# A change to a kernel

A Trainium2 kernel in raw Bass. Each change is traced through the code before it is run; then its result is given, and at the end why.

## The inputs

From the reference program:

~~~python
D_MODEL = 1024
BATCH = 1
SEQ = 512
DEPTH = 2
DEC_BATCH = 1
DEC_SEQ = 32
PAST_LEN = 1024
CHUNK = 64
N_EVEN = (DEPTH + 1) // 2
N_ODD = DEPTH // 2
EPS = 1e-6
A_CHUNK = 128
A_WIDTH = D_MODEL // 2
A_HEADS = 4
A_GROUP = A_WIDTH // A_HEADS
B_HEAD_DIM = 64
B_Q_HEADS = (D_MODEL // 2) // B_HEAD_DIM
B_KV_HEADS = 2
B_GROUPS = B_Q_HEADS // B_KV_HEADS
B_WINDOW = 128
B_WIN_CHUNKS = B_WINDOW // CHUNK
B_QW = B_Q_HEADS * B_HEAD_DIM
B_KW = B_KV_HEADS * B_HEAD_DIM
ROPE_DIMS = B_HEAD_DIM // 4
ROPE_THETA = 500000.0
AB_IN = 2 * A_WIDTH + B_QW + 2 * B_KW
AB_OUT = A_WIDTH + B_QW
C_WINDOWS = (2, 4, 8, 16)
C_GROUPS = len(C_WINDOWS)
C_GROUP = D_MODEL // C_GROUPS
C_HIST = max(C_WINDOWS) - 1
D_FF = -(-8 * D_MODEL // (3 * 256)) * 256
kernel_name = 'hybrid_streaming_encoder_step'
_drawn_inputs = setup_inputs
def setup_inputs(seed: int = 0) -> dict:
    key = jax.random.key(seed)
    ks = jax.random.split(key, 18)
    f32 = jnp.float32
    nrm = lambda k, shape, s: jax.random.normal(k, shape, f32) * s
    return {
        'x_prompt': nrm(ks[0], (BATCH, SEQ, D_MODEL), 1.0),
        'x_sample': nrm(ks[1], (DEC_BATCH, DEC_SEQ, D_MODEL), 1.0),
        'cache_b_k': nrm(ks[2], (N_EVEN, DEC_BATCH, B_WINDOW, B_KV_HEADS, B_HEAD_DIM), 1.0),
        'cache_b_v': nrm(ks[3], (N_EVEN, DEC_BATCH, B_WINDOW, B_KV_HEADS, B_HEAD_DIM), 1.0),
        'state_c_pool': nrm(ks[4], (N_ODD, DEC_BATCH, C_HIST, D_MODEL), 1.0),
        'norm_g': 1.0 + nrm(ks[5], (DEPTH, 4, D_MODEL), 0.05),
        'ab_w_in': nrm(ks[6], (N_EVEN, D_MODEL, AB_IN), D_MODEL ** -0.5),
        'a_ln_g': 1.0 + nrm(ks[7], (N_EVEN, A_WIDTH), 0.05),
        'a_ln_b': nrm(ks[8], (N_EVEN, A_WIDTH), 0.02),
        'a_ws': nrm(ks[9], (N_EVEN, A_HEADS, A_CHUNK, A_CHUNK), A_CHUNK ** -0.5),
        'a_bs': 1.0 + nrm(ks[10], (N_EVEN, A_HEADS, A_CHUNK), 0.05),
        'b_sinks': nrm(ks[11], (N_EVEN, B_Q_HEADS), 0.5),
        'ab_w_out': nrm(ks[12], (N_EVEN, AB_OUT, D_MODEL), AB_OUT ** -0.5),
        'c_w': nrm(ks[13], (N_ODD, C_GROUPS, C_GROUP, C_GROUP), C_GROUP ** -0.5),
        'c_scale': 1.0 + nrm(ks[14], (N_ODD, D_MODEL), 0.05),
        'ffn_w_in': nrm(ks[15], (DEPTH, D_MODEL, 2 * D_FF), D_MODEL ** -0.5),
        'ffn_w_out': nrm(ks[16], (DEPTH, D_FF, D_MODEL), D_FF ** -0.5),
    }
def setup_inputs(seed=0):
    import zlib
    import numpy as np
    out = dict(_drawn_inputs(seed))
    spreads = {}
    factors = {'a_ln_b': 2.956, 'b_sinks': 8.0}
    for name, (base, spread) in spreads.items():
        noise = np.random.default_rng([zlib.crc32(name.encode()), seed]).standard_normal(out[name].shape)
        drawn = base * np.exp(spread * noise) if base else spread * noise
        out[name] = __import__('jax').numpy.asarray(drawn.astype(out[name].dtype))
    for name, factor in factors.items():
        out[name] = (out[name] * factor).astype(out[name].dtype)
    return out
~~~

## The kernel

This version passes the check below. Parts that the changes do not touch are left out, as marked.

~~~python
from contextlib import ExitStack
import concourse.bass as bass
import numpy as np
from concourse import mybir
F32 = mybir.dt.float32
F32R = mybir.dt.float32r
ACT = mybir.ActivationFunctionType
ALU = mybir.AluOpType
AX = mybir.AxisListType
P = 128
D = 1024
KC = D // P
SEQ, DEC, PAST = 512, 32, 1024
TOK = SEQ + DEC
HALF = TOK // 2
DFF = 2816
FC = DFF // P
CHUNK = 64
NCH = SEQ // CHUNK
HD = 64
AW = 512
AH = 4
NQ, NKV = 8, 2
ROPE, THETA = 16, 500000.0
WIN = 128
HIST = 15
POOLS = (2, 4, 8, 16)
EPS = 1e-6
MASKED = -1e30
SCALE = HD ** -0.5
# ... lines 31 to 34 left out
POOL_OUT = [(t0 + (HIST if t0 else 0), t0 + n) for t0, n in POOL_TILES]
TAIL, TAIL_SEQ = POOL_TILES[-1][1], SEQ - POOL_TILES[-1][0]
TAIL_OUT = TOK - POOL_OUT[-1][0]
POOL_AT = 512 - POOL_OUT[-1][0]
# ... lines 39 to 41 left out
OUT_STEPS = [(d, None) for d in range(4)] + [(d, b) for b in range(2) for d in range(4, KC)]
OUT_BANKS = (2, 4, 0)
NORM_POST = (1, 4, 6, 9)
Z_BEFORE = (0, len(OUT_STEPS), len(OUT_STEPS) + KC, len(OUT_STEPS) + 3 * KC)
# ... lines 46 to 68 stand in the diff
    return 3 if U_OUT <= m < U_FI[0] else 1
def loaded(m):
    return 16 * sum(unit_dmas(j) for j in range(m % NRAW, m + 1, NRAW))
# ... lines 72 to 97 left out
def build(nc, x_prompt, x_sample, cache_k, cache_v, state, norm_g, ab_w_in, ln_g, ln_b, a_ws, a_bs, b_sinks,
          ab_w_out, c_w, c_scale, ffn_w_in, ffn_w_out, constants,
          y_p, y_s, bk_p, bv_p, cp_p, bk_s, bv_s, cp_s, av_s):
    with ExitStack() as ctx:
        def sb(name, shape, dt=F32, scope=ctx):
            return scope.enter_context(nc.sbuf_tensor(name, shape, dt))
        def sem(name):
            return ctx.enter_context(nc.semaphore(name))
        ps = ctx.enter_context(nc.psum_tensor("ps", [P, 8 * 512], F32))
        def flat(b, c0, n, p=P):
            return ps[0:p, b * 512 + c0:b * 512 + c0 + n]
        def pair(b):
# ... lines 110 to 115 stand in the diff
        xhi = sb("xhi", [P, KC, TOK], F32R)
        with ExitStack() as used:
            xlo = sb("xlo", [P, KC, TOK], F32R, used)
        z = sb("z", [P, KC, TOK])
        raw = sb("raw", [P, NRAW, UNIT])
        whi = sb("whi", [P, NSPLIT, UNIT], F32R)
        wlo = sb("wlo", [P, NSPLIT, UNIT], F32R)
        r_post = sb("r_post", [P, TOK])
        r_pre = sb("r_pre", [P, TOK])
        acc_post = sb("acc_post", [P, TOK])
        acc_pre = sb("acc_pre", [P, TOK])
        tmp = sb("tmp", [P, 2, TOK])
        tmp2 = sb("tmp2", [P, 2, TOK])
# ... lines 129 to 136 left out
        def gain(layer, j, k):
            c = (layer * 4 + j) * KC + k
            return gains[:, c:c + 1]
        def scale_c(k):
            return gains[:, 64 + k:65 + k]
# ... lines 142 to 183 left out
        with ExitStack() as pool_scope:
            h_tok = sb("h_tok", [P, NT, D], F32, pool_scope)
            z_pool = sb("z_pool", [P, KC, TOK], F32, pool_scope)
# ... lines 187 to 194 left out
        w_loaded = [sem(f"w_loaded{i}") for i in range(NRAW)]
        w_hi, w_lo, w_used = sem("w_hi"), sem("w_lo"), sem("w_used")
# ... lines 197 to 199 left out
        sinks_loaded, kc_loaded, vc_loaded = sem("sinks_loaded"), sem("kc_loaded"), sem("vc_loaded")
        hist_loaded, band_loaded = sem("hist_loaded"), sem("band_loaded")
        set_up, set_sample, set_stats, set_gaps = sem("set_up"), sem("set_sample"), sem("set_stats"), sem("set_gaps")
        gains_turned, gains_ready = sem("gains_turned"), sem("gains_ready")
        x_turned, h_first, x_squared = sem("x_turned"), sem("h_first"), sem("x_squared")
        ws_turned, wm_ready, kc_turned, kc_ready = sem("ws_turned"), sem("wm_ready"), sem("kc_turned"), sem("kc_ready")
# ... lines 206 to 212 stand in the diff
        v_evacuated, rope_swapped, rope_sined, rope_cosined = sem("v_evacuated"), sem("rope_swapped"), sem("rope_sined"), sem("rope_cosined")
        rope_done, k_s_ready, k_turned, k_out_ready = sem("rope_done"), sem("k_s_ready"), sem("k_turned"), sem("k_out_ready")
        gate_done, gate_biased, sinks_ready = sem("gate_done"), sem("gate_biased"), sem("sinks_ready")
        scored, s_masked, topped, peaked = sem("scored"), sem("s_masked"), sem("topped"), sem("peaked")
        shifted, sink_shifted, exp_done, summed = sem("shifted"), sem("sink_shifted"), sem("exp_done"), sem("summed")
        den_ready, rden_ready, p_ready = sem("den_ready"), sem("rden_ready"), sem("p_ready")
        p_turned, p_t_ready, pv_done, att_hi, att_lo = sem("p_turned"), sem("p_t_ready"), sem("pv_done"), sem("att_hi"), sem("att_lo")
        u_evacuated, u_gelu, ya_ready, ya_hi, ya_lo = sem("u_evacuated"), sem("u_gelu"), sem("ya_ready"), sem("ya_hi"), sem("ya_lo")
        v_ready, rope_scaled = sem("v_ready"), sem("rope_scaled")
# ... lines 222 to 228 stand in the diff
            return n + 1 if n < 5 else n
        block = ctx.enter_context(nc.Block())
        @block.sync
        def _(sp):
# ... lines 233 to 237 left out
            def tiles(m, n=UNIT):
                return raw[:, m % NRAW, 0:n]
# ... lines 240 to 254 left out
            for t in range(4):
                m = U_IN + 6 + t
                raw_free(m)
                for g in range(NKV):
                    c = qo + (4 * g + t) * HD
                    sp.dma_start(tiles(m).rearrange("p (k g n) -> p k g n", k=KC, g=NKV)[:, :, g, :],
                                 rows[:, :, c:c + HD]).then_inc(w_loaded[m % NRAW], 16)
            for t in range(4):
                m = U_IN + 10 + t
# ... lines 264 to 271 stand in the diff
                sp.dma_start(dst[:, 0:4, :], out_rows[0:AW, cols].rearrange("(k p) n -> p k n", p=P))\
                    .then_inc(w_loaded[m % NRAW], 16)
                for g in range(NKV):
                    r = AW + g * 4 * HD
                    sp.dma_start(dst[g * HD:(g + 1) * HD, 4:8, :],
                                 out_rows[r:r + 4 * HD, cols].rearrange("(t d) n -> d t n", t=4))\
                        .then_inc(w_loaded[m % NRAW], 16)
            def load_ffn(layer):
# ... lines 280 to 290 left out
                with sp.Fori(0, KC // 2) as i:
                    for j in range(8):
                        m = base + j
                        sp.wait_ge(w_lo, i * 8 + (m - NRAW + 1))
                        a, b = PIECES[j % 4]
                        col = i * (2 * P) + (j // 4) * P
# ... lines 297 to 307 stand in the diff
                    sp.wait_ge(y_ready_act, t // 2 + 1)
                else:
                    sp.wait_ge(y_ready_dve, t // 2 + 1)
                dst = y_p[0, t0:t0 + n, :] if t0 < SEQ else y_s[0]
                sp.dma_start(dst, y_tok[0:n, t, :]).then_inc(y_stored, 16)
            sp.wait_ge(y_stored, 16 * NT)
        @block.tensor
        def _(pe):
# ... lines 316 to 332 left out
            def spread_half(n, b):
                pe.wait_ge(rstd_ready, n + 1)
                for t, w in enumerate((P, P, HALF - 2 * P)):
                    lhs, rhs = rstd[:, 3 * b + t:3 * b + t + 1].broadcast_to([P, P]), ident[:, P - w:P]
                    mm = pe.matmul(flat(6, P + t * P, w), lhs, rhs, start=True, stop=True)
                mm.then_inc(rstd_spread, 1)
# ... lines 339 to 468 left out
            def weigh_values(c):
# ... lines 470 to 479 left out
                for g in range(NKV):
                    cols = slice(g * HD, (g + 1) * HD)
# ... lines 482 to 498 left out
            for i in range(NCH + 3):
# ... lines 500 to 503 left out
                if 1 <= i <= NCH + 1:
                    turn_probs(i - 1)
# ... lines 506 to 512 stand in the diff
                for n, k in enumerate((4, 5, 6, 7, 0, 1, 2, 3)):
                    if e == 0 and n == 0:
                        pe.wait_ge(att_lo, NCH + 1)
                    if e == 0 and k < 4:
                        pe.wait_ge(ya_lo, k + 1)
                    if b is None:
# ... lines 519 to 525 stand in the diff
                if e == 9:
                    spread_half(1, 0)
            def ffn_layer(layer, n_post):
                base = U_FI[layer]
# ... lines 530 to 576 left out
            for k in range(KC):
# ... lines 578 to 582 left out
                for t, (c, w) in enumerate(POOL_TILES):
                    mm = pe.matmul(flat(2 * (k % 3), t * P, P, w), h[:, k, c:c + w], gain_diag[:, k, :],
                                   start=True, stop=True)
                mm.then_inc(h_turned, 1)
# ... lines 587 to 596 stand in the diff
                    pe.wait_ge(band_loaded, 64)
                    pe.wait_ge(band_dve, 1)
                    pe.wait_ge(band_act, 1)
                if n >= 2:
                    pe.wait_ge(x_lo, X_POOL + n - 1)
                for t, (a, b) in enumerate(POOL_OUT):
                    w = P if t < NT - 1 else TAIL + HIST
                    mm = pe.matmul(flat(bank, POOL_AT + a, b - a), h_tok[0:w, t, cols], band_r[t][0:w, g, :],
# ... lines 605 to 641 stand in the diff
                if k == 0:
                    pe.wait_ge(r_ready, spreads(9))
# ... lines 644 to 652 left out
        def _(act):
            def hi_part(m, i=0, step=0):
                if step:
                    act.wait_ge(w_loaded[m % NRAW], i * (16 * step // NRAW) + loaded(m))
                    act.wait_ge(w_used, i * step + (m - NSPLIT + 1))
                else:
                    act.wait_ge(w_loaded[m % NRAW], loaded(m))
                    if m >= NSPLIT:
                        act.wait_ge(w_used, m - NSPLIT + 1)
                n = unit_columns(m)
                act.activation(whi[:, m % NSPLIT, 0:n], raw[:, m % NRAW, 0:n], ACT.Copy).then_inc(w_hi, 1)
            def root_half(n, b):
                act.wait_ge(sum_ready, n)
                c = slice(3 * b, 3 * b + 3)
                act.activation(rms[:, c], flat(6, 3 * b, 3), ACT.Sqrt, scale=1.0 / D, bias=eps[:, :]).then_inc(rms_ready, 1)
            def keep_spread_half(n, b):
                act.wait_ge(rstd_spread, spreads(n))
                act.activation(r_post[:, frames(b)], flat(6, P, HALF), ACT.Copy).then_inc(r_ready, 1)
# ... lines 671 to 755 left out
            def attended_hi(c):
                act.wait_ge(pv_done, c + 1)
                cols, src = attended(c)
# ... lines 759 to 779 left out
            for t in range(AH):
                act.wait_ge(ya_ready, t + 1)
                act.activation(yhi[:, t, :], gated[:, t, :], ACT.Copy).then_inc(ya_hi, 1)
            def evacuate_z(e, out, squares, src, scale=1.0):
                act.activation(out, src, ACT.Copy, scale=scale)
                if e >= 2:
                    act.wait_ge(acc_added, e - 1)
                act.activation(squares, src, ACT.Square, scale=scale).then_inc(z_evacuated, 1)
# ... lines 788 to 800 stand in the diff
                    if k == 0:
                        act.activation(acc_pre[:, frames(b)], h[:, k, frames(b)], ACT.Square).then_inc(h_squared, 1)
                    else:
# ... lines 804 to 833 stand in the diff
                keep_spread(NORM_POST[s], r_post)
                for k in range(KC):
                    act.wait_ge(h_added, H_BEFORE[s] + k + 1)
                    if split is not None:
                        act.activation(xhi[:, k, :], h[:, k, :], ACT.Copy, scale=split(k)).then_inc(x_hi, 1)
                    if k == 0:
                        act.activation(acc_pre[:, :], h[:, k, :], ACT.Square).then_inc(h_squared, 1)
                    else:
                        if k >= 3:
                            act.wait_ge(pre_added, H_BEFORE[s] + k - 1)
                        act.activation(tmp2[:, k % 2, :], h[:, k, :], ACT.Square).then_inc(h_squared, 1)
                    if follow and k:
                        follow(k - 1)
                    if k == 4 and late is not None:
                        hi_part(late)
                if follow:
                    follow(KC - 1)
# ... lines 851 to 893 left out
            def keep_turned_h(k):
                act.wait_ge(h_turned, k + 1)
                c = slice(k * P, (k + 1) * P)
# ... lines 897 to 903 stand in the diff
            for t in (2, 3):
# ... lines 905 to 924 stand in the diff
            for e in range(KC):
# ... lines 926 to 942 stand in the diff
            keep_spread(9, r_post)
            for t, (t0, n) in enumerate(TILES):
                if t % 2 == 0:
                    act.wait_ge(y_turned, t + 1)
                    act.activation(y_tok[0:n, t, :], flat(0 if t == NT - 1 else 2 * t, 0, D, n), ACT.Copy)\
                        .then_inc(y_ready_act, 1)
        @block.vector
        def _(dve):
            def lo_part(m, i=0, step=0):
                dve.wait_ge(w_hi, i * step + (m + 1) if step else m + 1)
                s, n = m % NSPLIT, unit_columns(m)
                dve.tensor_tensor(wlo[:, s, 0:n], raw[:, m % NRAW, 0:n], whi[:, s, 0:n].bitcast(F32), ALU.subtract)\
                    .then_inc(w_lo, 1)
# ... lines 956 to 962 left out
            def invert_half(n, b):
                dve.wait_ge(rms_ready, n + 1)
                if n == 6:
                    dve.wait_ge(pool_out_ready, 1)
                c = slice(3 * b, 3 * b + 3)
                dve.reciprocal(rstd[:, c], rms[:, c]).then_inc(rstd_ready, 1)
# ... lines 969 to 1010 left out
            half = ROPE // 2
# ... lines 1012 to 1064 left out
            def shift(c):
# ... lines 1066 to 1072 left out
                scale = SCALE
# ... lines 1074 to 1076 left out
                if c == NCH:
# ... lines 1078 to 1081 left out
                    srcs, scale = [dst[:, g:g + 1, :] for g in range(NKV)], 1.0
# ... lines 1083 to 1103 left out
            def attended_lo(c):
                n = DEC if c == NCH else CHUNK
                cols, src = slice(c * CHUNK, c * CHUNK + n), flat(7, 0, 4 * n).rearrange("p (t q) -> p t q", t=4)
# ... lines 1107 to 1129 left out
            def add_squares(s, n, slot, i=0, step=0, b=None):
                n += Z_BEFORE[s]
                if step:
                    dve.wait_ge(z_evacuated, i * step + (n + 1))
                    dve.wait_ge(acc_added, i * step + n)
                else:
                    dve.wait_ge(z_evacuated, n + 1)
                    if n:
# ... lines 1138 to 1185 stand in the diff
                for k in range(KC):
# ... lines 1187 to 1193 stand in the diff
                        lo_part(late)
            def ffn_layer(layer, n_post):
                invert(n_post + 1)
                dve.wait_ge(r_ready, spreads(n_post + 1))
                dve.wait_ge(out_stored, 16 * MIXER_STORES[layer])
                base = U_FI[layer]
# ... lines 1200 to 1224 left out
                with dve.Fori(0, KC // 2 - 1) as i:
                    for d in range(2):
                        for j in range(4):
                            lo_part(base + 4 * d + j + 4, i, 8)
                        add_squares(s, d, d, i, 2)
                for d in range(2):
                    for j in range(4):
                        m = base + 8 * (KC // 2 - 1) + 4 * d + j + 4
                        if m < U_END and not (d == 1 and j == 3):
# ... lines 1234 to 1240 stand in the diff
            dve.tensor_scalar(band_r[0][:, :, :], band_first[:, :, :], rstd[:, 0:1], None, ALU.mult)
# ... lines 1242 to 1273 stand in the diff
                dve.wait_ge(y_turned, t + 1)
                dve.tensor_copy(y_tok[:, t, :], flat(2 * t, 0, D)).then_inc(y_ready_dve, 1)
        @block.gpsimd
        def _(pool):
# ... lines 1278 to 1303 left out
            for c in range(NCH + 1):
# ... lines 1305 to 1308 left out
                pool.tensor_tensor(p, p, rden[:, b, 0:n].unsqueeze(2).broadcast_to([P, n, w]), ALU.mult).then_inc(p_ready, 1)
            for t in range(AH):
# ... lines 1311 to 1331 stand in the diff
            pool.tensor_tensor(gain_diag[:, :, :], ident[:, :].unsqueeze(1).broadcast_to([P, KC, P]),
                               gains[:, c:c + KC].unsqueeze(2).broadcast_to([P, KC, P]), ALU.mult).then_inc(diag_ready, 1)
            pool.dma_start(h_tok[TAIL:TAIL + HIST, NT - 1, :], state[0, 0]).then_inc(hist_loaded, 16)
            c = P + 2 * TOK
            for dst in (band_first, band_later, band_last):
                n = 4 * dst.shape[2]
                pool.dma_start(dst[:, :, :].rearrange("p g n -> p (g n)"), constants[:, c:c + n]).then_inc(band_loaded, 16)
                c += n
# ... lines 1340 to 1346 stand in the diff
                .then_inc(pool_out_ready, 1)
# ... lines 1348 to 1355 stand in the diff
_OUTS = [(1, SEQ, D), (1, DEC, D), (1, 1, WIN, NKV, HD), (1, 1, WIN, NKV, HD), (1, 1, HIST, D),
         (1, 1, DEC, NKV, HD), (1, 1, DEC, NKV, HD), (1, 1, HIST, D), (1, 1, DEC, AH, P)]
# ... lines 1358 to 1373 left out
~~~

## The check

Each version is built for the chip and then run in the instruction-level simulator with its race detector on. The run must end, and the outputs must be finite and agree with the reference within bounds. A version can fail by a data race, a semaphore race, a deadlock, NaN or inf, wrong values, a read of memory that it has not written, or a refusal by the build. The simulator fills memory that was never written with NaN and refuses most reads of bytes that still belong to an earlier tile.

## Change 1, to the kernel above

~~~diff
--- before.py
+++ after.py
@@ -46,23 +46,22 @@
 H_BEFORE = (0, 2 * KC, 3 * KC, 5 * KC)
 X_FFN, X_POOL = (KC, 4 * KC), 3 * KC
 POOL_BANKS = ((4, 5), (0, 1, 2, 3))
-SUM_AT, SPREAD_AT = (1, 1), (5, 5)
-GROUPS = (0, 1, 2, 3)
+SUM_AT, SPREAD_AT = (0, 0), (3, 3)
 U_IN = 0
 U_OUT = U_IN + 14
-U_FI = (U_OUT + len(OUT_STEPS), U_OUT + len(OUT_STEPS) + 2 * FC + 4 * KC + 4)
+U_FI = (U_OUT + KC, U_OUT + KC + 2 * FC + 4 * KC + 2)
 U_FO = (U_FI[0] + 2 * FC, U_FI[1] + 2 * FC)
 U_C = U_FO[0] + 4 * KC
 U_END = U_FO[1] + 4 * KC
 NRAW, NSPLIT = 2, 4
-assert U_C + 4 == U_FI[1]
+assert U_C + 2 == U_FI[1]
 UNIT = 8 * P
 def unit_columns(m):
     for base in U_FO:
         if base <= m < base + 4 * KC:
             a, b = PIECES[(m - base) % 4]
             return (b - a) * P
-    return 4 * P if U_C <= m < U_C + 4 else UNIT
+    return UNIT
 def unit_dmas(m):
     if U_IN + 6 <= m < U_IN + 10:
         return 2
@@ -110,6 +109,8 @@
             return ps[:, b * 512:(b + 2) * 512].rearrange("p (b n) -> p b n", b=2)[:, :, 0:HALF]
         def frames(b):
             return slice(b * HALF, (b + 1) * HALF)
+        def quarter(k):
+            return tmp[:, k % 2, frames(k // 2 % 2)]
         def halves(ap):
             return ap.rearrange("p (b n) -> p b n", b=2)
         h = sb("h", [P, KC, TOK])
@@ -206,7 +207,8 @@
         sum_ready, rms_ready, rstd_ready = sem("sum_ready"), sem("rms_ready"), sem("rstd_ready")
         rstd_spread, r_ready = sem("rstd_spread"), sem("r_ready")
         z_evacuated, acc_zeroed, acc_added = sem("z_evacuated"), sem("acc_zeroed"), sem("acc_added")
-        z_scaled, h_added, h_squared, pre_added = sem("z_scaled"), sem("h_added"), sem("h_squared"), sem("pre_added")
+        z_scaled, half_scaled_dve, half_scaled_pool = sem("z_scaled"), sem("half_scaled_dve"), sem("half_scaled_pool")
+        h_added, h_squared, pre_added = sem("h_added"), sem("h_squared"), sem("pre_added")
         x_hi, x_lo = sem("x_hi"), sem("x_lo")
         va_gelu, va_stats, va_bn, ln_rms_ready = sem("va_gelu"), sem("va_stats"), sem("va_bn"), sem("ln_rms_ready")
         ln_rstd_ready, va_normed, va_scaled, va_ready = sem("ln_rstd_ready"), sem("va_normed"), sem("va_scaled"), sem("va_ready")
@@ -222,7 +224,7 @@
         gu_scaled, silu_done, m_ready, m_hi, m_lo = sem("gu_scaled"), sem("silu_done"), sem("m_ready"), sem("m_hi"), sem("m_lo")
         diag_ready, h_turned, h_tok_ready = sem("diag_ready"), sem("h_turned"), sem("h_tok_ready")
         band_dve, band_act, pooled, pool_out_ready = sem("band_dve"), sem("band_act"), sem("pooled"), sem("pool_out_ready")
-        pool_done = sem("pool_done")
+        pool_done, out_half_done, z_squared = sem("pool_done"), sem("out_half_done"), sem("z_squared")
         y_turned, y_ready_act, y_ready_dve = sem("y_turned"), sem("y_ready_act"), sem("y_ready_dve")
         y_stored, out_stored = sem("y_stored"), sem("out_stored")
         def spreads(n):
@@ -264,8 +266,8 @@
                 raw_free(m)
                 sp.dma_start(tiles(m).rearrange("p (k n) -> p k n", k=KC), rows[:, :, t * P:(t + 1) * P])\
                     .then_inc(w_loaded[m % NRAW], 16)
-            for e, (d, b) in enumerate(OUT_STEPS):
-                m = U_OUT + e
+            for d in range(KC):
+                m = U_OUT + d
                 raw_free(m)
                 dst = tiles(m).rearrange("p (k n) -> p k n", k=KC)
                 cols = slice(d * P, (d + 1) * P)
@@ -297,11 +299,12 @@
                         sp.dma_start(tiles(m, (b - a) * P).rearrange("p (c n) -> p c n", n=P),
                                      w_out[:, a:b, bass.ds(col, P)]).then_inc(w_loaded[m % NRAW], 16)
             load_ffn(0)
-            for j, g in enumerate(GROUPS):
+            for j in range(2):
                 m = U_C + j
                 raw_free(m)
-                sp.dma_start(tiles(m, 4 * P).rearrange("p (k n) -> p k n", k=2),
-                             c_w[0, g].rearrange("(k p) n -> p k n", p=P)).then_inc(w_loaded[m % NRAW], 16)
+                sp.dma_start(tiles(m).rearrange("p (k n) -> p k n", k=4),
+                             c_w[0, 2 * j:2 * j + 2].rearrange("g m n -> (g m) n").rearrange("(k p) n -> p k n", p=P))\
+                    .then_inc(w_loaded[m % NRAW], 16)
             load_ffn(1)
             for t, (t0, n) in enumerate(TILES):
                 if t % 2 == 0:
@@ -506,7 +509,7 @@
                 if i >= 2:
                     weigh_values(i - 2)
             for e, (d, b) in enumerate(OUT_STEPS):
-                m = U_OUT + e
+                m = U_OUT + d
                 pe.wait_ge(w_lo, m + 1)
                 if e >= 3:
                     pe.wait_ge(z_evacuated, e - 2)
@@ -519,7 +522,7 @@
                         mm = both_halves(OUT_BANKS[e % 3], m, k, yhi, ylo, k, n == 0, n == KC - 1)
                     else:
                         mm = one_half(OUT_BANKS[e % 3], b, m, k, yhi, ylo, k, n == 0, n == KC - 1)
-                mm.then_inc(w_used, 1)
+                mm.then_inc(out_half_done if b == 0 else w_used, 1)
                 if e == 8:
                     pe.wait_ge(acc_added, 8)
                     sum_squares_half(1, 0)
@@ -587,10 +590,9 @@
             pe.wait_ge(pre_added, H_BEFORE[2])
             sum_squares(5, acc_pre)
             def pool_chunk(n):
-                g = GROUPS[n // 2]
-                c = 2 * g + n % 2
+                g = n // 2
                 bank = 2 * (n % 2)
-                cols = slice(c * P, (c + 1) * P)
+                cols = slice(n * P, (n + 1) * P)
                 if n == 0:
                     pe.wait_ge(h_tok_ready, KC)
                     pe.wait_ge(hist_loaded, 16)
@@ -605,37 +607,37 @@
                                    start=True, stop=True)
                 mm.then_inc(pooled, 1)
             def pool_product(e, b):
-                j, o = divmod(e, 2)
-                g = GROUPS[j]
-                m = U_C + j
+                g, o = divmod(e, 2)
+                m = U_C + g // 2
                 s = m % NSPLIT
                 if b == 0 and o == 0:
                     pe.wait_ge(w_lo, m + 1)
-                    pe.wait_ge(x_lo, X_POOL + 2 * (j + 1))
+                    pe.wait_ge(x_lo, X_POOL + 2 * (g + 1))
                 ring = POOL_BANKS[b]
                 if e >= len(ring):
                     pe.wait_ge(z_evacuated, Z_BEFORE[2] + KC * b + e - len(ring) + 1)
                 for k in range(2):
-                    w = slice(k * 2 * P + o * P, k * 2 * P + (o + 1) * P)
+                    w = slice(((g % 2 * 2 + k) * 2 + o) * P, ((g % 2 * 2 + k) * 2 + o + 1) * P)
                     mm = product(flat(ring[e % len(ring)], 0, HALF), whi[:, s, w], wlo[:, s, w],
                                  xhi[:, 2 * g + k, frames(b)], xlo[:, 2 * g + k, frames(b)], k == 0, k == 1)
-                if b and o:
+                if b and e % 4 == 3:
                     mm.then_inc(w_used, 1)
                 else:
                     mm.then_inc(pool_done, 1)
-            for j in range(len(GROUPS) + 1):
+            for j in range(len(POOLS) + 1):
                 for o in range(2):
-                    if j < len(GROUPS):
+                    if j < len(POOLS):
                         pool_chunk(2 * j + o)
                 for o in range(2):
                     if j:
                         pool_product(2 * (j - 1) + o, 0)
             for e in range(KC):
                 pool_product(e, 1)
-                if e == 3:
+                if e == 2:
                     pe.wait_ge(acc_added, Z_BEFORE[2] + KC)
                     sum_squares_half(6, 0)
-            spread_half(6, 0)
+                if e == 5:
+                    spread_half(6, 0)
             ffn_layer(1, 7)
             for k in range(KC):
                 pe.wait_ge(h_added, H_BEFORE[3] + k + 1)
@@ -788,13 +790,16 @@
             def evacuate_out(e):
                 d, b = OUT_STEPS[e]
                 bank = OUT_BANKS[e % 3]
-                act.wait_ge(w_used, U_OUT + e + 1)
+                if b == 0:
+                    act.wait_ge(out_half_done, e - 3)
+                else:
+                    act.wait_ge(w_used, U_OUT + d + 1)
                 if b is None:
                     evacuate_z(e, halves(z[:, d, :]), halves(tmp2[:, e % 2, :]), pair(bank))
                 else:
                     evacuate_z(e, z[:, d, frames(b)], tmp2[:, e % 2, frames(b)], flat(bank + b, 0, HALF))
-            def residual_half(s, b, ks, split):
-                for k in ks:
+            def residual_half(s, b, split, between):
+                for k in range(KC):
                     n = H_BEFORE[s] + KC * b + k
                     act.wait_ge(h_added, n + 1)
                     act.activation(xhi[:, k, frames(b)], h[:, k, frames(b)], ACT.Copy, scale=split(k)).then_inc(x_hi, 1)
@@ -804,30 +809,26 @@
                         if k >= 3:
                             act.wait_ge(pre_added, n - 1)
                         act.activation(tmp2[:, k % 2, frames(b)], h[:, k, frames(b)], ACT.Square).then_inc(h_squared, 1)
-            def first_steps():
+                    if k in between:
+                        between[k]()
+            def after_mixer_ab():
+                def step(e):
+                    evacuate_out(e)
+                    hi_part(U_OUT + e)
                 for e in range(8):
                     evacuate_out(e)
-                    hi_part(U_OUT + e + 4)
+                    if e < 4:
+                        hi_part(U_OUT + 4 + e)
                 warm(ACT.Sqrt)
-                evacuate_out(8)
-                hi_part(U_OUT + 12)
+                step(8)
                 root_half(1, 0)
-                evacuate_out(9)
-                hi_part(U_OUT + 13)
+                step(9)
                 keep_spread_half(1, 0)
                 split = lambda k: gain(0, 2, k)
-                residual_half(0, 0, range(0, 2), split)
-                evacuate_out(10)
-                hi_part(U_OUT + 14)
-                residual_half(0, 0, range(2, 5), split)
-                evacuate_out(11)
-                hi_part(U_OUT + 15)
-                residual_half(0, 0, range(5, 6), split)
-                root_half(2, 1)
-                residual_half(0, 0, range(6, 8), split)
+                residual_half(0, 0, split, {0: lambda: step(10), 2: lambda: evacuate_out(11), 4: lambda: root_half(2, 1)})
                 keep_spread_half(2, 1)
-                residual_half(0, 1, range(KC), split)
-            first_steps()
+                residual_half(0, 1, split, {5: lambda: hi_part(U_FI[0] + 3)})
+            after_mixer_ab()
             def residual(s, split, late, follow=None):
                 warm(ACT.Sqrt)
                 root(NORM_POST[s])
@@ -897,7 +898,7 @@
                 act.activation(h_tok[0:TAIL, NT - 1, c], flat(2 * (k % 3) + 1, 0, P, TAIL), ACT.Copy)
                 act.activation(h_tok[:, 0:NT - 1, c], flat(2 * (k % 3), 0, 512).rearrange("p (t n) -> p t n", n=P),
                                ACT.Copy).then_inc(h_tok_ready, 1)
-            residual(1, None, U_C + 3, keep_turned_h)
+            residual(1, None, U_FI[1] + 1, keep_turned_h)
             root(5)
             act.wait_ge(band_loaded, 64)
             act.wait_ge(rstd_ready, 6)
@@ -905,20 +906,23 @@
                 op = act.activation(band_r[t][:, :, :], band_later[:, :, :], ACT.Copy, scale=rstd[:, t:t + 1])
             op.then_inc(band_act, 1)
             def pool_evacuate(e, b):
-                j, o = divmod(e, 2)
-                c = 2 * GROUPS[j] + o
-                if b and o:
-                    act.wait_ge(w_used, U_C + j + 1)
+                if b and e % 4 == 3:
+                    act.wait_ge(w_used, U_C + e // 4 + 1)
                 else:
-                    act.wait_ge(pool_done, KC + j + 1 if b else e + 1)
-                evacuate_z(Z_BEFORE[2] + KC * b + e, z_pool[:, c, frames(b)], tmp2[:, e % 2, frames(b)],
-                           flat(POOL_BANKS[b][e % len(POOL_BANKS[b])], 0, HALF), scale_c(c))
-            for j in range(len(GROUPS) + 1):
+                    act.wait_ge(pool_done, KC + e - e // 4 + 1 if b else e + 1)
+                if b:
+                    act.wait_ge(acc_added, Z_BEFORE[2] + KC + e - 1)
+                    act.activation(tmp2[:, e % 2, frames(1)], flat(POOL_BANKS[1][e % 4], 0, HALF), ACT.Square,
+                                   scale=scale_c(e)).then_inc(z_squared, 1)
+                    return
+                evacuate_z(Z_BEFORE[2] + KC * b + e, z_pool[:, e, frames(b)], tmp2[:, e % 2, frames(b)],
+                           flat(POOL_BANKS[b][e % len(POOL_BANKS[b])], 0, HALF), scale_c(e))
+            for j in range(len(POOLS) + 1):
                 for o in range(2):
-                    if j < len(GROUPS):
+                    if j < len(POOLS):
                         n = 2 * j + o
                         act.wait_ge(pooled, n + 1)
-                        act.activation(xhi[:, 2 * GROUPS[j] + o, :], flat(2 * o, POOL_AT, TOK), ACT.Copy).then_inc(x_hi, 1)
+                        act.activation(xhi[:, n, :], flat(2 * o, POOL_AT, TOK), ACT.Copy).then_inc(x_hi, 1)
                 for o in range(2):
                     if j:
                         pool_evacuate(2 * (j - 1) + o, 0)
@@ -926,17 +930,14 @@
                 pool_evacuate(e, 1)
                 if e == 3:
                     root_half(6, 0)
-                if e in (1, 3, 5):
-                    hi_part(U_FI[1] + e // 2)
-            keep_spread_half(6, 0)
+                if e == 4:
+                    hi_part(U_FI[1] + 2)
+                if e == 6:
+                    keep_spread_half(6, 0)
             split_1 = lambda k: gain(1, 2, k)
-            residual_half(2, 0, range(0, 3), split_1)
-            hi_part(U_FI[1] + 3)
-            residual_half(2, 0, range(3, 6), split_1)
-            root_half(7, 1)
-            residual_half(2, 0, range(6, 8), split_1)
+            residual_half(2, 0, split_1, {4: lambda: root_half(7, 1)})
             keep_spread_half(7, 1)
-            residual_half(2, 1, range(KC), split_1)
+            residual_half(2, 1, split_1, {5: lambda: hi_part(U_FI[1] + 3)})
             ffn_layer(1, 7)
             warm(ACT.Sqrt)
             root(9)
@@ -1138,48 +1139,47 @@
                         dve.wait_ge(acc_added, n)
                 c = slice(0, TOK) if b is None else frames(b)
                 dve.tensor_tensor(acc_post[:, c], acc_post[:, c], tmp2[:, slot, c], ALU.add).then_inc(acc_added, 1)
-            def residual_half(s, b, ks, post, split, x_before, source):
+            def residual_half(s, b, layer, source, between):
                 c = frames(b)
+                def scale(k):
+                    n = H_BEFORE[s] + KC * b + k
+                    if n >= 4:
+                        dve.wait_ge(h_added, n - 3)
+                    dve.tensor_tensor(quarter(k), source[:, k, c], r_post[:, c], ALU.mult).then_inc(half_scaled_dve, 1)
                 def lo(k):
-                    dve.wait_ge(x_hi, x_before + KC * b + k + 1)
-                    dve.scalar_tensor_tensor(xlo[:, k, c], h[:, k, c], split(k), xhi[:, k, c].bitcast(F32),
+                    dve.wait_ge(x_hi, X_FFN[layer] + KC * b + k + 1)
+                    dve.scalar_tensor_tensor(xlo[:, k, c], h[:, k, c], gain(layer, 2, k), xhi[:, k, c].bitcast(F32),
                                              ALU.mult, ALU.subtract).then_inc(x_lo, 1)
-                for k in ks:
-                    n = H_BEFORE[s] + KC * b + k
-                    if n >= 2:
-                        dve.wait_ge(h_added, n - 1)
-                    dve.tensor_tensor(tmp[:, k % 2, c], source[:, k, c], r_post[:, c], ALU.mult).then_inc(z_scaled, 1)
-                    if k > ks[0]:
+                scale(0)
+                for k in range(KC):
+                    if k % 2 and k < KC - 1:
+                        scale(k + 1)
+                    dve.wait_ge(half_scaled_pool if k % 2 else half_scaled_dve, KC // 2 * (2 * layer + b) + k // 2 + 1)
+                    dve.scalar_tensor_tensor(h[:, k, c], quarter(k), gain(layer, 1, k), h[:, k, c],
+                                             ALU.mult, ALU.add).then_inc(h_added, 1)
+                    if k:
                         lo(k - 1)
-                    dve.wait_ge(z_scaled, n + 1)
-                    dve.scalar_tensor_tensor(h[:, k, c], tmp[:, k % 2, c], post(k), h[:, k, c],
-                                             ALU.mult, ALU.add).then_inc(h_added, 1)
-                lo(ks[-1])
-            def first_steps():
-                half = (lambda b, ks: residual_half(0, b, ks, lambda k: gain(0, 1, k), lambda k: gain(0, 2, k),
-                                                    X_FFN[0], z))
+                    if k in between:
+                        between[k]()
+                lo(KC - 1)
+            def after_mixer_ab():
+                def step(e):
+                    add_squares(0, e, e % 2, b=1)
+                    lo_part(U_OUT + e)
                 dve.wait_ge(acc_zeroed, 1)
                 for e in range(8):
-                    lo_part(U_OUT + e + 4)
+                    if e < 4:
+                        lo_part(U_OUT + 4 + e)
                     add_squares(0, e, e % 2, b=OUT_STEPS[e][1])
-                add_squares(0, 8, 0, b=1)
-                lo_part(U_OUT + 12)
+                step(8)
                 invert_half(1, 0)
-                add_squares(0, 9, 1, b=1)
-                lo_part(U_OUT + 13)
+                step(9)
                 dve.wait_ge(r_ready, spreads(1))
-                half(0, range(0, 2))
-                add_squares(0, 10, 0, b=1)
-                lo_part(U_OUT + 14)
-                half(0, range(2, 5))
-                add_squares(0, 11, 1, b=1)
-                lo_part(U_OUT + 15)
-                half(0, range(5, 6))
-                invert_half(2, 1)
-                half(0, range(6, 8))
+                residual_half(0, 0, 0, z, {0: lambda: step(10), 2: lambda: add_squares(0, 11, 1, b=1),
+                                            4: lambda: invert_half(2, 1)})
                 dve.wait_ge(r_ready, spreads(2))
-                half(1, range(KC))
-            first_steps()
+                residual_half(0, 1, 0, z, {5: lambda: lo_part(U_FI[0] + 3)})
+            after_mixer_ab()
             def residual(s, layer, late):
                 invert(NORM_POST[s])
                 dve.wait_ge(r_ready, spreads(NORM_POST[s]))
@@ -1187,7 +1187,7 @@
                     n = H_BEFORE[s] + k
                     dve.wait_ge(h_added, n - 1)
                     dve.tensor_tensor(tmp[:, k % 2, :], z[:, k, :], r_post[:, :], ALU.mult).then_inc(z_scaled, 1)
-                    dve.wait_ge(z_scaled, n + 1)
+                    dve.wait_ge(z_scaled, KC * (s // 2) + k + 1)
                     dve.scalar_tensor_tensor(h[:, k, :], tmp[:, k % 2, :], gain(layer, 3, k), h[:, k, :],
                                              ALU.mult, ALU.add).then_inc(h_added, 1)
                     if k == 5 and late is not None:
@@ -1234,7 +1234,7 @@
                             lo_part(m)
                     add_squares(s, KC - 2 + d, d)
             ffn_layer(0, 2)
-            residual(1, 0, U_C + 3)
+            residual(1, 0, U_FI[1] + 1)
             invert(5)
             dve.wait_ge(band_loaded, 64)
             dve.wait_ge(rstd_ready, 6)
@@ -1242,32 +1242,28 @@
             dve.tensor_scalar(band_r[NT - 1][0:TAIL, :, :], band_last[0:TAIL, :, :], rstd[0:TAIL, NT - 1:NT], None, ALU.mult)
             dve.tensor_scalar(band_r[1][:, :, :], band_later[:, :, :], rstd[:, 1:2], None, ALU.mult).then_inc(band_dve, 1)
             dve.wait_ge(acc_zeroed, 3)
-            for j in range(len(GROUPS) + 1):
+            for j in range(len(POOLS) + 1):
                 for o in range(2):
-                    if j < len(GROUPS):
-                        c = 2 * GROUPS[j] + o
+                    if j < len(POOLS):
+                        c = 2 * j + o
                         dve.wait_ge(x_hi, X_POOL + 2 * j + o + 1)
                         dve.tensor_tensor(xlo[:, c, :], flat(2 * o, POOL_AT, TOK), xhi[:, c, :].bitcast(F32), ALU.subtract)\
                             .then_inc(x_lo, 1)
                 for o in range(2):
                     if j:
                         add_squares(2, 2 * (j - 1) + o, o, b=0)
-            half_1 = (lambda b, ks: residual_half(2, b, ks, lambda k: gain(1, 1, k), lambda k: gain(1, 2, k),
-                                                  X_FFN[1], z_pool))
             for e in range(KC):
+                dve.wait_ge(z_squared, e + 1)
+                dve.tensor_scalar(z_pool[:, e, frames(1)], flat(POOL_BANKS[1][e % 4], 0, HALF), scale_c(e), None, ALU.mult)\
+                    .then_inc(z_evacuated, 1)
                 add_squares(2, KC + e, e % 2, b=1)
                 if e == 3:
                     invert_half(6, 0)
-                if e in (1, 3, 5):
-                    lo_part(U_FI[1] + e // 2)
             dve.wait_ge(r_ready, spreads(6))
-            half_1(0, range(0, 3))
-            lo_part(U_FI[1] + 3)
-            half_1(0, range(3, 6))
-            invert_half(7, 1)
-            half_1(0, range(6, 8))
+            residual_half(2, 0, 1, z_pool, {4: lambda: invert_half(7, 1)})
             dve.wait_ge(r_ready, spreads(7))
-            half_1(1, range(KC))
+            dve.wait_ge(w_lo, U_FI[1] + 3)
+            residual_half(2, 1, 1, z_pool, {5: lambda: lo_part(U_FI[1] + 3)})
             ffn_layer(1, 7)
             residual(3, 1, None)
             for t in (1, 3):
@@ -1311,21 +1307,34 @@
                 pool.wait_ge(u_gelu, t + 1)
                 pool.wait_ge(gate_biased, t + 1)
                 pool.tensor_tensor(gated[:, t, :], gated[:, t, :], u_raw[:, t, :], ALU.mult).then_inc(ya_ready, 1)
-            def add_squares(s):
-                for b in range(1 if s % 2 else 2):
-                    c = slice(0, TOK) if s % 2 else frames(b)
+            def add_square(s, b, k):
+                n = H_BEFORE[s] + KC * (b or 0) + k
+                c = slice(0, TOK) if b is None else frames(b)
+                pool.wait_ge(h_squared, n + 1)
+                if k == 0:
+                    pool.sem_inc(pre_added, 1)
+                    return
+                pool.wait_ge(pre_added, n)
+                pool.tensor_tensor(acc_pre[:, c], acc_pre[:, c], tmp2[:, k % 2, c], ALU.add).then_inc(pre_added, 1)
+            def residual_halves(s, source, n_post):
+                def scale(b, k):
+                    n = H_BEFORE[s] + KC * b + k
+                    if n >= 4:
+                        pool.wait_ge(h_added, n - 3)
+                    pool.tensor_tensor(quarter(k), source[:, k, frames(b)], r_post[:, frames(b)], ALU.mult)\
+                        .then_inc(half_scaled_pool, 1)
+                for b in range(2):
+                    pool.wait_ge(r_ready, spreads(n_post + b))
+                    scale(b, 1)
+                    scale(b, 3)
                     for k in range(KC):
-                        n = H_BEFORE[s] + KC * b + k
-                        pool.wait_ge(h_squared, n + 1)
-                        if k == 0:
-                            pool.sem_inc(pre_added, 1)
-                            continue
-                        pool.wait_ge(pre_added, n)
-                        pool.tensor_tensor(acc_pre[:, c], acc_pre[:, c], tmp2[:, k % 2, c], ALU.add).then_inc(pre_added, 1)
+                        add_square(s, b, k)
+                        if k in (1, 3):
+                            scale(b, k + 4)
             def zero_sum(n):
                 pool.wait_ge(sum_ready, n)
                 pool.memset(acc_post[:, :], 0.0).then_inc(acc_zeroed, 1)
-            add_squares(0)
+            residual_halves(0, z, 1)
             zero_sum(2)
             pool.wait_ge(w_used, U_FO[0] + 4 * KC)
             c = (4 + 0) * KC
@@ -1340,7 +1349,8 @@
             pool.dma_start(band_r[NT - 1][TAIL:TAIL + HIST, :, :].rearrange("p g n -> p (g n)"),
                            constants[TAIL:TAIL + HIST, c - n:c]).then_inc(band_loaded, 16)
             zero_sum(4)
-            add_squares(1)
+            for k in range(KC):
+                add_square(1, None, k)
             pool.wait_ge(h_tok_ready, KC)
             pool.wait_ge(rstd_ready, 6)
             pool.tensor_scalar(pool_out[0:TAIL, :], h_tok[0:TAIL, NT - 1, :], rstd[0:TAIL, NT - 1:NT], None, ALU.mult)\
@@ -1348,8 +1358,13 @@
             pool.wait_ge(pool_out_ready, 1)
             pool.dma_start(cp_p[0, 0], pool_out[TAIL_SEQ - HIST:TAIL_SEQ, :]).then_inc(out_stored, 16)
             pool.dma_start(cp_s[0, 0], pool_out[TAIL - HIST:TAIL, :]).then_inc(out_stored, 16)
+            m = U_FI[1] + 2
+            pool.wait_ge(w_hi, m + 1)
+            pool.wait_ge(w_lo, m)
+            pool.tensor_tensor(wlo[:, m % NSPLIT, :], raw[:, m % NRAW, :], whi[:, m % NSPLIT, :].bitcast(F32), ALU.subtract)\
+                .then_inc(w_lo, 1)
             pool.wait_ge(out_stored, 16 * MIXER_STORES[1])
-            add_squares(2)
+            residual_halves(2, z_pool, 6)
             zero_sum(7)
 _INS = ["x_prompt", "x_sample", "cache_b_k", "cache_b_v", "state_c_pool", "norm_g", "ab_w_in", "a_ln_g", "a_ln_b",
         "a_ws", "a_bs", "b_sinks", "ab_w_out", "c_w", "c_scale", "ffn_w_in", "ffn_w_out"]
~~~

### Trace

1. Hunks in order.
 - Constants: SUM_AT, SPREAD_AT change; output-projection units go from 12 to 8, c_w units from 4 to 2; every `U_*` value after `U_OUT` moves.
 - `quarter(k)`: four half-width slots of `tmp`.
 - New semaphores: half_scaled_dve, half_scaled_pool, out_half_done, z_squared.
 - SP: one load per d; c_w loaded two groups per unit.
 - PE: projection takes unit `U_OUT + d`; pool products re-index weights, w_used, pool_done; sum and spread of norm 6 move.
 - Act: evacuate_out, residual_half, after_mixer_ab, pool_evacuate.
 - DVE: residual_half uses quarters; z_scaled target changes; it evacuates z_pool second halves.
 - Pool: scales odd k, adds squares, and makes wlo for one unit.

2. Unit numbers. OUT_STEPS has 12 entries. U_OUT=14, U_FI[0]=22, U_FO[0]=66, U_C=98, U_FI[1]=100, U_FO[1]=144, U_END=176. The assert gives 98+2=100. All bases stay even, so raw slot parity is kept. `loaded(m)` counts three DMAs for units 14..21, matching one plus NKV=2 DMAs in SP. The FFN tail on DVE reaches 66+24+4+2+4=100, and the late unit is `U_FI[1] + 1`=101, so no unit is skipped.

3. Do two projection steps sharing one unit lose it too early? Steps 0..3 increment w_used to 15..18. Steps 4..7 have b=0 and raise out_half_done to 1..4; steps 8..11 raise w_used to 19..22. Act waits `out_half_done, e - 3`, 1 at e=4 and 4 at e=7, and `w_used, U_OUT + d + 1`, 19 at e=8. Units 18..21 fill all four split slots. `hi_part(22)` waits w_used 22-4+1=19, after step 8, the last reader of slot 2. `hi_part(25)` needs 22, step 11. Closed.

4. Mixer deadlock walk. The raw_free body is left out; the loop form is `w_lo >= m - NRAW + 1`. Under that form unit 22 needs w_lo 21, unit 24 needs 23, from DVE step(8). Act step(8) precedes root_half(1,0); PE sums after acc_added 8, and DVE inverts after step(8). PE spread after step 9 needs rstd_ready 2, available by then. Act step(9) needs w_used 20, incremented before that spread. No cycle.

5. residual_half(0,0). DVE k=0 adds h, then step(10) waits z_evacuated 11; Act squares k=0, then step(10) evacuates 10, waiting acc_added 9, already made by DVE step(9). DVE k=2 increments h_added to 3 before waiting z_evacuated 12; Act k=2 needs h_added 3, then evacuates 11. At k=4 Act roots, needing acc_added 12 through PE, issued by DVE at k=2; DVE inverts at its own k=4 after h_added 5. Act's k=4 square needs pre_added 3, from Pool's k=2. No cycle.

6. Quarters. k=0..3 map to (0,f0), (1,f0), (0,f1), (1,f1), repeated by k+4. A writer at n waits `h_added, n - 3`: k=5 waits 2, so the k=1 reader is finished; b=1,k=0 (n=8) waits 5, so k=4 is finished. Pool scales 1 and 3, then 5 after add 1 and 7 after add 3. DVE k=5 waits half_scaled_pool 3, the third Pool scale; b=1,k=1 waits 4+0+1=5. DVE scales 0,2,4,6 and waits 1..4. Layer 1 starts at 8 for each. Middle and last counts agree.

7. Does the full-width residual(1) overwrite a quarter in use? Its n=16 waits h_added 15, covering k=6, the last reader of a quarter in tmp row 0; n=17 waits 16, covering k=7. Going the other way, Pool's k=1 at n=25 waits only h_added 22, while residual(1) k=7 reads row 1 under count 24. The preceding `r_ready, spreads(6)` wait descends from DVE invert(5) and the bands, which need h_turned data and H_BEFORE[2]=24 additions. Ordered. z_scaled is incremented by full residuals in the printed lines: targets 1..8 for s=1 and 9..16 for s=3.

8. Sources of Pool's new reads. z and r_post are SBUF, legal for GpSimd. z halves reach Pool through z_evacuated, acc_added, sum, rms, rstd and r_ready. Later overwrites of r_post, z and z_pool follow h_added, whose DVE operation consumed Pool's scaled quarter.

9. c_w layout. Two 256x256 groups become 512 rows, k=4 by 256 columns, exactly UNIT=1024. Group g, input chunk k, output o starts at `((g % 2 * 2 + k) * 2 + o) * P`: g=3,k=1,o=1 gives 7P..8P. Correct.

10. Pool-product counts. b=0 raises pool_done to 8. b=1 e=0,1,2 give 9,10,11; e=3 gives w_used 99; e=4,5,6 give 12,13,14; e=7 gives w_used 100. Act's formula gives 12 at e=4 and 14 at e=6, and 99 and 100 for e=3,7. Agrees.

11. Can PE overwrite a PSUM bank while Act or DVE reads it? Act squares and increments z_squared; DVE then reads the same bank and increments z_evacuated. PE at e=4 waits 20+8+1=29, DVE's e=0 increment, which follows both reads. Act's next square uses another bank. The Trainium skill's PSUM page makes same-bank accesses by two engines a collision, and here they are serialized. First b=1 products in banks 0..3 follow x_lo X_POOL+8, the last chunk read. Act squares wait acc_added 27+e, protecting tmp2 slot e-2.

12. Is z_evacuated a semaphore race with two producers? DVE has waited 28 in `add_squares(2, 7)` before its first increment to 29. It confirms each increment in add_squares, ending at 36. Act's FFN increments come after norm 7, which needs acc_added 36. Closed.

13. Norm 6. PE sums after e=2, needing acc_added 28, and spreads after e=5, needing DVE's e=3 inversion. Act e=3 needs w_used 99, already issued; PE e=5 needs z_evacuated 30, DVE e=1. Act keeps the spread after e=6, which PE issues after spreading. No cycle. The b=0 and b=1 rstd columns are disjoint, and invert_half(6) still waits for pool_out.

14. Pool's lo part of unit 102. It waits w_hi 103 and w_lo 102. Act's hi_part(102) needs w_used 99, so slot 2's unit 98 is finished. Pool increments w_lo to 103. DVE waits `w_lo, U_FI[1] + 3`=103 before lo_part(103), so the two producers are ordered. hi_part(103) needs w_used 100, from e=7. Pool reaches this line after pool_out, before residual_halves(2), so it does not wait on itself. Its operands are full-width SBUF with the same dtypes as DVE's form. The skill does not say F32R output from GpSimd is forbidden.

15. pre_added: Pool's `sem_inc` for k=0 follows h_squared; k=1 waits n, and Act's k>=3 waits n-1, so tmp2's previous add is complete. Scales placed between adds do not alter these counts.

16. SUM_AT and SPREAD_AT take effect in left-out FFN lines; their effect on that schedule cannot be followed. The printed lines supply part of the weights and sums those phases need.

17. Weighing: no printed fault found. The riskiest new access is Pool's write of wlo slot 2 alongside DVE's w_lo count; `dve.wait_ge(w_lo, U_FI[1] + 3)` closes it. Remaining doubt lies in the unseen use of SUM_AT. A pass is forecast.

Verdict before the run: it passes the check (chance of passing: 82 in 100).

### Result

The version passed the check.

## Why change 1 passed

A near version deadlocked:

~~~text
DeadlockException: Deadlock detected!
simulate(): machine quiescent with 24 timeline(s) still parked — deadlock:
  core 0 I-2516: parked on SemWait { wait: SyncWait { sync_type: semaphore, id: 145, ant_name: Some("h_added"), wait_mode: sem_ge_imm, wait_value: Some(17), wait_reg: None }, receive_overhead_ns: 12 }
  core 0 I-4128: parked on SemWait { wait: SyncWait { sync_type: semaphore, id: 145, ant_name: Some("h_added"), wait_mode: sem_ge_imm, wait_value: Some(17), wait_reg: None }, receive_overhead_ns: 8 }
[cut]
~~~

From that version to this one (the hunks that bear on the fault; 16 others are left out):

~~~diff
--- before.py
+++ after.py
@@ -1184,5 +1188,5 @@
                     dve.wait_ge(h_added, n - 1)
                     dve.tensor_tensor(tmp[:, k % 2, :], z[:, k, :], r_post[:, :], ALU.mult).then_inc(z_scaled, 1)
-                    dve.wait_ge(z_scaled, n + 1)
+                    dve.wait_ge(z_scaled, KC * (s // 2) + k + 1)
                     dve.scalar_tensor_tensor(h[:, k, :], tmp[:, k % 2, :], gain(layer, 3, k), h[:, k, :],
                                              ALU.mult, ALU.add).then_inc(h_added, 1)
~~~

The place where this most easily breaks is the retargeted wait in the full-width `residual`. The half residuals no longer raise `z_scaled`: DVE raises `half_scaled_dve` and Pool `half_scaled_pool`. In the printed lines only `residual(1, ...)` and `residual(3, ...)` raise it.

`dve.wait_ge(z_scaled, KC * (s // 2) + k + 1)` therefore asks for 1 to 8 when s=1 and 9 to 16 when s=3, exactly the increments made.

The near version kept `n + 1`. At s=1, k=0, n is 16, so it asks for 17 when the count is 1. `h_added`, at 16 after the two mixer halves, never becomes 17. Both printed parks are on `h_added` 17. They are likely Act's `H_BEFORE[s] + k + 1` and the tensor engine's wait before turning h. DVE's own park on `z_scaled` is not in the shown part of the message.

In the kernel before the change the same wait worked because each half step also raised `z_scaled`, giving 16 before s=1.

The deciding rule comes from the code: a wait needs increments that add up to at least the value it names. The other new handoffs also close: bank reuse waits for `z_evacuated`, which DVE raises after `z_squared`, and Pool's `w_lo` step is fenced by `dve.wait_ge(w_lo, U_FI[1] + 3)`.

On a chip. No chip run of this version is shown, and a pass in the simulator leaves that open.

The trace in hindsight. The forecast was right. Step 7 decided it: it found that full residuals alone raise `z_scaled` and recounted the targets as 1..8 and 9..16, though the last step named the `w_lo` handoff as riskiest.

Step 5 is false in "waiting acc_added 9, already made by DVE step(9)": count 9 is made by step(8), while step(9) makes 10. The wait is met either way.

Step 4 rested on the unseen body of `raw_free`. The norm-2 sum in step 5 and all of step 16 rested on left-out lines that use `SUM_AT` and `SPREAD_AT`. The pass settles, for the simulator, that these cause no deadlock or wrong value. It also settles that the build takes Pool's F32R output.

To carry over. When a change moves some increments of a shared semaphore to new semaphores, recount every remaining wait on the old one from the increments that are left, including waits whose target is computed from a global step index.
